# A change to a kernel

A Trainium2 kernel in Tile. Each change is traced through the code before it is run; then its result is given, and at the end why.

## The inputs

From the reference program:

~~~python
D_MODEL = 1024
BATCH = 1
SEQ = 256
DEPTH = 1
GMLP_WIDTH = D_MODEL
GMLP_GROUPS = 4
GMLP_CHUNK = 128
N_HEADS = 8
HEAD_DIM = D_MODEL // N_HEADS
ATTN_WIDTH = N_HEADS * HEAD_DIM
MOBA_BLOCK = 256
MOBA_TOPK = 3
MOBA_QCHUNK = 16
N_EXPERTS = 32
TOP_K = 4
D_EXPERT = D_MODEL
SWIGLU_LIMIT = 7.0
SWIGLU_ALPHA = 1.702
MOE_BLOCK = 256
LN_EPS = 1e-5
DEEPNORM_ALPHA = (2 * DEPTH) ** 0.25
DEEPNORM_BETA = (8 * DEPTH) ** -0.25
IN_SPLITS = (GMLP_WIDTH, GMLP_WIDTH, ATTN_WIDTH, ATTN_WIDTH, ATTN_WIDTH, D_MODEL, D_MODEL)
IN_COLS = sum(IN_SPLITS)
kernel_name = "hybrid_gmlp_moba_moe_deepnorm"
_drawn_inputs = setup_inputs
def setup_inputs(seed: int = 0) -> dict:
    key = jax.random.key(seed)
    ks = jax.random.split(key, 24)
    f32 = jnp.float32
    def nrm(k, shape, scale):
        return jax.random.normal(k, shape, f32) * scale
    D, L, E, F = D_MODEL, DEPTH, N_EXPERTS, D_EXPERT
    C, G = GMLP_CHUNK, GMLP_GROUPS
    return {
        "x": nrm(ks[0], (BATCH, SEQ, D), 1.0),
        "ln_in_g": 1.0 + nrm(ks[1], (D,), 0.02),
        "ln_in_b": nrm(ks[2], (D,), 0.02),
        "w_in": nrm(ks[3], (L, D, IN_COLS), D ** -0.5),
        "gmlp_ln_g": 1.0 + nrm(ks[4], (L, GMLP_WIDTH), 0.02),
        "gmlp_ln_b": nrm(ks[5], (L, GMLP_WIDTH), 0.02),
        "w_spatial": nrm(ks[6], (L, G, C, C), C ** -0.5),
        "b_spatial": 1.0 + nrm(ks[7], (L, G, C), 0.02),
        "w_branch_a": nrm(ks[8], (L, GMLP_WIDTH, D), GMLP_WIDTH ** -0.5),
        "w_branch_b": nrm(ks[9], (L, ATTN_WIDTH, D), ATTN_WIDTH ** -0.5),
        "w_out": nrm(ks[10], (L, D, D), DEEPNORM_BETA * D ** -0.5),
        "ln_mix_g": 1.0 + nrm(ks[11], (L, D), 0.02),
        "ln_mix_b": nrm(ks[12], (L, D), 0.02),
        "w_router": nrm(ks[13], (L, D, E), D ** -0.5),
        "b_router": nrm(ks[14], (L, E), 0.01),
        "w_up": nrm(ks[15], (L, E, D, 2 * F), D ** -0.5),
        "b_up": nrm(ks[16], (L, E, 2 * F), 0.01),
        "w_down": nrm(ks[17], (L, E, F, D), DEEPNORM_BETA * F ** -0.5),
        "b_down": nrm(ks[18], (L, E, D), 0.01),
        "ln_ffn_g": 1.0 + nrm(ks[19], (L, D), 0.02),
        "ln_ffn_b": nrm(ks[20], (L, D), 0.02),
    }
def setup_inputs(seed=0):
    import zlib
    import numpy as np
    out = dict(_drawn_inputs(seed))
    spreads = {}
    factors = {'gmlp_ln_g': 74.075,
     'gmlp_ln_b': 79.767,
     'b_spatial': 58.538,
     'b_router': 3.477,
     'b_up': 8.0,
     'b_down': 8.0,
     'ln_ffn_g': 23.04,
     'ln_ffn_b': 23.807}
    for name, (base, spread) in spreads.items():
        noise = np.random.default_rng([zlib.crc32(name.encode()), seed]).standard_normal(out[name].shape)
        drawn = base * np.exp(spread * noise) if base else spread * noise
        out[name] = __import__('jax').numpy.asarray(drawn.astype(out[name].dtype))
    for name, factor in factors.items():
        out[name] = (out[name] * factor).astype(out[name].dtype)
    return out
~~~

## The kernel

This version passes the check below. Parts that the changes do not touch are left out, as marked.

~~~python
from contextlib import ExitStack
import concourse.bass as bass
import concourse.tile as tile
from concourse import mybir
from concourse._compat import with_exitstack
FT = mybir.dt.float32
FR = mybir.dt.float32r
BF = mybir.dt.bfloat16
I32 = mybir.dt.int32
U32 = mybir.dt.uint32
AF = mybir.ActivationFunctionType
OP = mybir.AluOpType
AX = mybir.AxisListType
PSUM = bass.MemoryType.PSUM
P = 128
D = 1024
T = 2
NC = 8
H = 8
HD = 128
G = 4
# ... lines 22 to 28 stand in the diff
MS = {mybir.EngineType.PE}
STARTS = {mybir.EngineType.PE, mybir.EngineType.DVE, mybir.EngineType.Activation}
TRIPLE = (8, 10, 12)
BLOCKS = [2, 2] + [3 if p in TRIPLE else 2 - p % 2 for p in range(2, NE)]
N2, N3 = 15, 3
GRP = 8
NOV = 32
NB = NE + NOV
EPS = 1e-5
LIMIT = 7.0
# ... lines 39 to 41 left out
def tile_kernel(ctx: ExitStack, tc: tile.TileContext, x, ln_in_g, ln_in_b, w_in, gmlp_ln_g, gmlp_ln_b,
                w_spatial, b_spatial, w_branch_a, w_branch_b, w_out, ln_mix_g, ln_mix_b, w_router,
                b_router, w_up, b_up, w_down, b_down, ln_ffn_g, ln_ffn_b, out):
    nc = tc.nc
    keep = ctx.enter_context(tc.tile_pool(name="keep", bufs=1))
    ringp = ctx.enter_context(tc.tile_pool(name="ring", bufs=1))
    small = ctx.enter_context(tc.tile_pool(name="small", bufs=2))
    s1 = ExitStack()
    bank = {"pool": s1.enter_context(tc.tile_pool(name="psum1", bufs=1, space=PSUM)), "mm": 4, "tp": 2, "at": 2}
    def ps_mm():
        return bank["pool"].tile([P, 512], FT, name="mm", bufs=bank["mm"])
    def ps_tp():
        return bank["pool"].tile([P, 512], FT, name="tp", bufs=bank["tp"])
    def ps_at():
        return bank["pool"].tile([P, 512], FT, name="at", bufs=bank["at"])
    def bcast(src, n):
        return bass.AP(tensor=src.tensor, offset=src.offset, ap=[[0, P], [1, n]])
    x_t = x[0].rearrange("(t p) d -> p t d", p=P)
    out_t = out[0].rearrange("(t p) d -> p t d", p=P)
    R = [ringp.tile([P, 8192], FT, name=f"R{i}") for i in range(4)]
    xn = keep.tile([P, T, D], FT, name="xn")
    acc = keep.tile([P, T, D], FT, name="acc")
    for t in range(T):
        nc.sync.dma_start(xn[:, t], x_t[:, t])
    ident = keep.tile([P, P], FT, name="ident")
    nc.vector.memset(ident, 1.0)
    nc.gpsimd.affine_select(ident, ident, pattern=[[-1, P]], compare_op=OP.is_equal, fill=0.0, base=0,
                            channel_multiplier=1)
    mhalf = keep.tile([P, 1], FT, name="mhalf")
# ... lines 71 to 78 left out
    bup_l = keep.tile([P, 512], FR, name="bup_l")
    def sub(r, lo, shape):
        n = shape[0] * shape[1] if len(shape) == 2 else shape[0]
        v = R[r][:, lo:lo + n]
# ... lines 83 to 86 left out
    G1 = sub(1, 4096, (T, D))
    G2 = sub(1, 6144, (T, D))
    q_s = sub(2, 0, (T, D))
    k_s = sub(2, 2048, (T, D))
    v_s = sub(2, 4096, (T, D))
# ... lines 92 to 97 left out
    va = sub(3, 2048, (T, D))
    ua = sub(3, 4096, (T, D))
    gmlp_gb = sub(3, 6144, (2, D))
    lnin_gb = sub(3, 0, (2, D))
# ... lines 102 to 104 left out
    bs_raw = R[2][:G, 3072:3072 + P]
# ... lines 106 to 109 left out
    names = ["va", "ua", "q", "k", "v", "ga", "A", "gb", "B", "O"]
    n_pieces = 2 * len(mats)
    def load_piece(i):
        src = mats[i // 2][:, (i % 2) * 512:(i % 2) * 512 + 512].rearrange("(c p) n -> p c n", p=P)
        dst = piece_v[i % 3]
        if i == 0:
            for j in range(4):
                nc.sync.dma_start(dst[:, 2 * j:2 * j + 2], src[:, 2 * j:2 * j + 2])
        else:
            nc.sync.dma_start(dst, src)
    wu = w_up[0].rearrange("e (p c) n -> e p (c n)", c=NC)
# ... lines 121 to 160 stand in the diff
    nc.sync.dma_start(ws_raw, w_spatial[0].rearrange("g t s -> t g s"))
    nc.sync.dma_start(bs_raw, b_spatial[0])
    nc.sync.dma_start(gmlp_gb[:, 0], bcast(gmlp_ln_g, D))
    nc.sync.dma_start(gmlp_gb[:, 1], bcast(gmlp_ln_b, D))
    nc.sync.dma_start(lnin_gb[:, 0], bcast(ln_in_g, D))
    nc.sync.dma_start(lnin_gb[:, 1], bcast(ln_in_b, D))
    nc.sync.dma_start(lm[:, 0], ln_mix_g[0].rearrange("(p c) -> p c", c=NC))
    nc.sync.dma_start(lm[:, 1], ln_mix_b[0].rearrange("(p c) -> p c", c=NC))
    nc.sync.dma_start(wr, w_router[0].rearrange("(p c) e -> p c e", c=NC))
    nc.sync.dma_start(rb, bcast(b_router[0], NE))
# ... lines 171 to 175 left out
    hTh = sp1.tile([P, NC, 256], FR, name="hTh")
    hTl = sp1.tile([P, NC, 256], FR, name="hTl")
    yTh = sp1.tile([P, NC, 256], FR, name="yTh")
    yTl = sp1.tile([P, NC, 256], FR, name="yTl")
    def ln_stats(src):
        st = small.tile([P, 2, 6], FT, name="st")
        for j in range(2):
            nc.vector.bn_stats(st[:, j], src[:, j * 512:(j + 1) * 512])
        mv = small.tile([P, 4], FT, name="mv")
        nc.vector.bn_aggr(mv[:, 0:2], st)
        nc.vector.tensor_scalar(mv[:, 2:3], mv[:, 1:2], EPS, None, op0=OP.add)
        nc.gpsimd.tensor_tensor(mv[:, 3:4], mv[:, 2:3], mhalf, op=OP.pow)
        def finish(dst):
            nc.vector.tensor_scalar(dst, src, mv[:, 0:1], mv[:, 3:4], op0=OP.subtract, op1=OP.mult)
        return finish
    def ln_norm(src, dst):
        ln_stats(src)(dst)
    def split_psum(ps, hi, lo):
        nc.scalar.activation(hi, ps, AF.Copy)
        nc.vector.tensor_tensor(lo, ps, hi.bitcast(FT), op=OP.subtract)
    lnc = sp1.tile([P, 2, NC], FT, name="lnc")
    def first_T(j):
        ps = ps_tp() if j < 2 else ps_at()
        for t in range(T):
            for i in range(2):
                c = 2 * j + i
                o = i * 256 + t * P
                nc.tensor.transpose(ps[:, o:o + P], xn[:, t, c * P:(c + 1) * P], ident)
        for i in range(2):
            c = 2 * j + i
            half = ps[:, i * 256:(i + 1) * 256]
            nc.scalar.activation(hTh[:, c], half, AF.Identity, scale=lnc[:, 0, c:c + 1], bias=lnc[:, 1, c:c + 1])
            nc.vector.tensor_scalar(tmp[:, c % 4], half, lnc[:, 0, c:c + 1], lnc[:, 1, c:c + 1], op0=OP.mult, op1=OP.add)
        o = 2 * j % 4
        nc.vector.tensor_tensor(hTl[:, 2 * j:2 * j + 2], tmp[:, o:o + 2], hTh[:, 2 * j:2 * j + 2].bitcast(FT),
                                op=OP.subtract)
# ... lines 212 to 214 left out
    def constants():
        iota = dict(allow_small_or_imprecise_dtypes=True)
        k = {}
        k["iota_e"] = keep.tile([P, NE], FT, name="iota_e")
        nc.gpsimd.iota(k["iota_e"], pattern=[[1, NE]], base=0, channel_multiplier=0, **iota)
        k["iota_s"] = keep.tile([P, 3 * CAP], FT, name="iota_s")
        nc.gpsimd.iota(k["iota_s"], pattern=[[1, 3 * CAP]], base=1, channel_multiplier=0, **iota)
        k["ones"] = keep.tile([P, P], BF, name="ones")
        nc.vector.memset(k["ones"], 1.0)
        k["before"] = keep.tile([P, P], BF, name="before")
        nc.gpsimd.affine_select(k["before"], k["ones"], pattern=[[1, P]], compare_op=OP.is_gt, fill=0.0, base=0,
                                channel_multiplier=-1)
        k["iota_p"] = keep.tile([P, 1], FT, name="iota_p")
        nc.gpsimd.iota(k["iota_p"], pattern=[[0, 1]], base=0, channel_multiplier=1, **iota)
# ... lines 229 to 235 stand in the diff
        k["rev_p"] = keep.tile([NE, 1], FT, name="rev_p")
        nc.gpsimd.iota(k["rev_p"], pattern=[[0, 1]], base=NE - 1, channel_multiplier=-1, **iota)
        k["ranked"] = keep.tile([NE, 1], FT, name="ranked")
        nc.vector.tensor_scalar(k["ranked"], k["iota_p"][:NE], 1.5, None, op0=OP.is_gt)
        k["fixed"] = keep.tile([NE, 1], FT, name="fixed")
        nc.vector.tensor_scalar(k["fixed"], k["iota_p"][:NE], 100.0, None, op0=OP.add)
        nc.vector.scalar_tensor_tensor(k["fixed"], k["iota_p"][:NE], 1.5, k["fixed"], op0=OP.is_lt, op1=OP.mult)
        k["code_of"] = keep.tile([NE, NE], FT, name="code_of")
        nc.gpsimd.iota(k["code_of"][:, 0:2], pattern=[[1, 2]], base=100, channel_multiplier=0, **iota)
        pairs = k["code_of"][:, 2:].rearrange("p (i s) -> p s i", s=2)
        nc.gpsimd.iota(pairs[:, 1], pattern=[[1, N2]], base=N2, channel_multiplier=0, **iota)
        first = (TRIPLE[0] - 2) // 2
        nc.gpsimd.iota(pairs[:, 0, :first], pattern=[[1, first]], base=N2 - first, channel_multiplier=0, **iota)
        nc.gpsimd.iota(pairs[:, 0, first:], pattern=[[1, N2 - first]], base=0, channel_multiplier=0, **iota)
        k["slots"] = keep.tile([NE, 8], FT, name="slots")
        nc.gpsimd.iota(k["slots"], pattern=[[CAP, 8]], base=0, channel_multiplier=0, **iota)
        k["number"] = keep.tile([NE, NOV], FT, name="number")
        nc.gpsimd.iota(k["number"], pattern=[[1, NOV]], base=0, channel_multiplier=0, **iota)
        return k
    def router_prep():
        ps = ps_at()
        for c in range(NC):
            nc.tensor.matmul(ps[:, :NE], lm[:, 1, c:c + 1].to_broadcast([P, P]), wr[:, c], start=c == 0, stop=c == NC - 1)
        nc.vector.tensor_tensor(rb, ps[:, :NE], rb, op=OP.add)
        wrg = wr
        nc.vector.tensor_tensor(wrg, wr, lm[:, 0, :, None].to_broadcast([P, NC, NE]), op=OP.mult)
        return wrg
    def split_bias():
        nc.scalar.activation(bup_h, bup, AF.Copy)
        nc.gpsimd.tensor_tensor(bup_l, bup, bup_h.bitcast(FT), op=OP.subtract)
    def spatial_prep():
        ps = ps_tp()
        for g in range(G):
            nc.tensor.transpose(ps[:, g * P:(g + 1) * P], ws_raw[:, g], ident)
        nc.scalar.activation(wsT, ps.rearrange("p (g s) -> p g s", g=G), AF.Copy)
        ps = ps_tp()
        nc.tensor.transpose(ps[:, :G], bs_raw, ident[:G, :G])
        nc.vector.tensor_copy(bsT, ps[:, :G])
    def to_T(src, dh, dl, halves=(0, 1)):
        for hf in halves:
            for t in range(T):
                ps = ps_tp()
# ... lines 278 to 364 left out
    def split(u):
# ... lines 366 to 370 left out
        lo = sp1.tile([P, 2, 512], FR, name="wlo", bufs=3)
        nc.scalar.activation(hi, w, AF.Copy)
        eng = nc.gpsimd if u in POOL_U else nc.vector
        eng.tensor_tensor(lo, w, hi.bitcast(FT), op=OP.subtract)
        wsplit[u] = (hi, lo)
    def evac(i, ps, ts=range(T)):
# ... lines 377 to 402 left out
    def product(i, first=None):
        a_h, a_l = {"A": (yTh, yTl), "B": (yTh, yTl)}.get(names[i // 2], (hTh, hTl))
        ps = [ps_mm(), ps_mm()]
        for j in range(4):
# ... lines 407 to 410 left out
            hi, lo = wsplit.pop(u)
# ... lines 412 to 421 left out
    with tc.manual_schedule(engines=STARTS):
        ps = ps_at()
        nc.tensor.transpose(ps[:, :2 * NC], lnrow, ident[:2 * NC, :2 * NC])
        nc.scalar.activation(lnc, ps[:, :2 * NC].rearrange("p (a c) -> p a c", a=2), AF.Copy)
# ... lines 426 to 434 left out
    for i in range(n_pieces):
        nm, hf = names[i // 2], i % 2
        ps = product(i) if i else ps0
        if 0 < i < n_pieces - 1:
            evac(i, ps)
        if i == n_pieces - 2:
            z_st = [small.tile([P, 2, 6], FT, name="st") for _ in range(T)]
            for t in range(T):
                nc.vector.bn_stats(z_st[t][:, 0], acc[:, t, :512])
        if i == 0:
            for t in range(T):
                nc.gpsimd.tensor_tensor(acc[:, t], xn[:, t], lnin_gb[:, 0], op=OP.mult)
                nc.gpsimd.tensor_tensor(acc[:, t], acc[:, t], lnin_gb[:, 1], op=OP.add)
            spatial_prep()
            const = constants()
            ones, before = const["ones"], const["before"]
# ... lines 451 to 453 left out
        if i + 3 < n_pieces:
            load_piece(i + 3)
        if nm == "va" and hf == 1:
            gmlp_norm()
        if nm == "q":
            if hf == 0:
                spatial()
            qk_T(q_s, qT, hf)
        if nm == "k":
            qk_T(k_s, kT, hf)
            if hf == 1:
# ... lines 465 to 474 stand in the diff
    def z_scale(t):
        nc.vector.tensor_scalar(mvs[t][:, 2:3], mvs[t][:, 1:2], EPS, None, op0=OP.add)
        nc.gpsimd.tensor_tensor(mvs[t][:, 3:4], mvs[t][:, 2:3], mhalf, op=OP.pow)
    evac(n_pieces - 1, ps, [0])
    nc.vector.bn_stats(z_st[0][:, 1], acc[:, 0, 512:])
    evac(n_pieces - 1, ps, [1])
    nc.vector.bn_aggr(mvs[0][:, 0:2], z_st[0])
    nc.vector.bn_stats(z_st[1][:, 1], acc[:, 1, 512:])
# ... lines 483 to 490 stand in the diff
    def ps_ac():
        return bank["pool"].tile([P, 1024], FT, name="ac", bufs=2)
    sp2 = ctx.enter_context(tc.tile_pool(name="s2", bufs=1, reuse_waits="tile"))
    xT = [sp2.tile([P, NC, GRP * CAP], FT, name=f"xT{i}") for i in range(2)]
    hT2 = xT[1]
    g_bc = sp2.tile([P, D], FT, name="g_bc")
    nc.sync.dma_start(g_bc, bcast(ln_mix_g[0], D))
    low, up = 0, 64
    tables = sp2.tile([P, D + T * P], FT, name="tables")
    gT = tables[:NE + 1, :T * P].rearrange("p (t q) -> p t q", t=T)
    rkT = tables[:NE, T * P:2 * T * P].rearrange("p (t q) -> p t q", t=T)
    bd = tables[up:up + NE + 1, :D]
    gD = tables[up:up + NE + 1, D:].rearrange("p (t q) -> p t q", t=T)
    gates = sp2.tile([P, T, NE + 1], FT, name="gates")
    nc.gpsimd.memset(gates[:, :, NE], ALPHA)
    iota_s, iota_p = const["iota_s"], const["iota_p"]
    def one_hot(dst, n, rank):
        nc.vector.tensor_scalar(dst, iota_s[:, :n], rank, None, op0=OP.is_equal)
    def gather(pt, dst, w, js=range(4)):
        for j in js:
            ps = (ps_tp if j % 2 else ps_at)()
# ... lines 512 to 516 left out
            for i in range(2):
                c = 2 * j + i
                if i:
                    nc.vector.tensor_scalar(dst[:, c, :w], ps[:, i * w:(i + 1) * w], lm[:, 0, c:c + 1],
                                            lm[:, 1, c:c + 1], op0=OP.mult, op1=OP.add)
                else:
                    nc.scalar.activation(dst[:, c, :w], ps[:, i * w:(i + 1) * w], AF.Identity,
                                         scale=lm[:, 0, c:c + 1], bias=lm[:, 1, c:c + 1])
    def weighted(rank, gate, k):
        ptg = sp2.tile([P, T, P], FT, name="ptg", bufs=4)
        for t in range(T):
            nc.vector.tensor_scalar(ptg[:, t].rearrange("p (n s) -> p n s", n=4),
                                    iota_s[:, None, k * CAP:(k + 1) * CAP].to_broadcast([P, 4, CAP]), rank(t), gate(t),
                                    op0=OP.is_equal, op1=OP.mult)
        return ptg
    def spread(ptg):
        ps = ps_tp()
        for t in range(T):
            nc.tensor.transpose(ps[:, t * P:(t + 1) * P], ptg[:, t], ident)
        qt = sp2.tile([P, T, P], FT, name="qt", bufs=4)
        nc.vector.tensor_copy(qt, ps[:, :T * P].rearrange("p (t q) -> p t q", t=T))
        return qt
    def bias_rows(e4):
        at = sp2.tile([P, P], FR, name="rows", bufs=3)
        nc.vector.tensor_scalar(at, const["rows"], e4, None, op0=OP.is_equal)
        return at
# ... lines 543 to 553 stand in the diff
        sg = sp2.tile([2 * CAP, 512], FT, name="sg", bufs=2)
        nc.vector.tensor_scalar(gg, ps[:2 * CAP], LIMIT, None, op0=OP.min)
        nc.scalar.activation(sg, gg, AF.Sigmoid, scale=SW_ALPHA)
        nc.vector.tensor_scalar(act, ps[2 * CAP:], LIMIT, -LIMIT, op0=OP.min, op1=OP.max)
        nc.gpsimd.tensor_tensor(gg, gg, sg, op=OP.mult)
        nc.vector.scalar_tensor_tensor(act, act, 1.0, gg, op0=OP.add, op1=OP.mult)
        return act
    def act_T(act):
        ps = ps_tp()
        v = act.rearrange("p (q c) -> p c q", c=4)
        for c in range(4):
            nc.tensor.transpose(ps[:, c * 2 * CAP:(c + 1) * 2 * CAP], v[:, c], ident[:2 * CAP, :2 * CAP])
# ... lines 566 to 581 stand in the diff
    def scatter(y, qt, to, start, stop):
        for t in range(T):
            for n in range(4):
                s = slice(n * CAP, (n + 1) * CAP)
                nc.tensor.matmul(to[n // 2][:, n % 2, t * 256:(t + 1) * 256], qt[s, t], y[s],
                                 start=start and t == 0, stop=stop and t == T - 1)
    tab = sp2.tile([P, 2 * T + 1, NB], FT, name="tab")
    ids = sp2.tile([P, NB], I32, name="ids")
    left = sp2.tile([P, 1], I32, name="left")
    e4 = sp2.tile([P, NE], FT, name="e4")
    fours = sp2.tile([P, 2], FT, name="fours")
    nc.gpsimd.iota(fours, pattern=[[4, 2]], base=0, channel_multiplier=0, allow_small_or_imprecise_dtypes=True)
    dyn["ids"] = ids
    cm = sp2.tile([NE, 16], FT, name="cm")
    keys = sp2.tile([NE, NE], FT, name="keys")
    perm = sp2.tile([NE, NB], FT, name="perm")
    shift = sp2.tile([NE, NB], FT, name="shift")
    nc.vector.memset(shift[:, :NE], 0.0)
    def place_counts():
        ps = ps_at()
# ... lines 602 to 607 left out
        nc.vector.scalar_tensor_tensor(keys, ps[:NE, :NE], 64.0, const["rev_e"], op0=OP.mult, op1=OP.add)
        nc.vector.memset(keys[:, 0:2], -1.0)
        nc.vector.tensor_scalar(key, count, 64.0, const["rev_p"], op0=OP.mult, op1=OP.add)
        nc.vector.tensor_scalar(keys, keys, key, None, op0=OP.is_gt)
        nc.vector.tensor_reduce(code, keys, axis=AX.X, op=OP.add)
        nc.vector.tensor_scalar(code, code, const["ranked"], const["fixed"], op0=OP.mult, op1=OP.add)
        nc.vector.tensor_scalar(perm[:, :NE], const["code_of"], code, None, op0=OP.is_equal)
        nc.vector.tensor_scalar(cap, code, N2 - 0.5, 1.0, op0=OP.is_lt, op1=OP.add)
        nc.vector.scalar_tensor_tensor(cap, code, N3 - 0.5, cap, op0=OP.is_lt, op1=OP.add)
        nc.vector.scalar_tensor_tensor(cap, code, 99.5, cap, op0=OP.is_gt, op1=OP.add)
        nc.vector.tensor_scalar(cap, cap, float(CAP), None, op0=OP.mult)
        nc.vector.tensor_tensor(over, count, cap, op=OP.subtract)
        nc.vector.tensor_scalar(cm[:, 8:16], const["slots"], over, None, op0=OP.is_lt)
        nc.vector.tensor_reduce(nl, cm[:, 8:16], axis=AX.X, op=OP.add)
        nb = sp2.tile([NE, 1], BF, name="nb")
        nc.vector.tensor_copy(nb, nl)
        return nb
    def place_left(nb):
        ps = ps_at()
        nc.tensor.matmul(ps[:NE, 0:1], before[:NE, :NE], nb, start=True, stop=True)
        nc.tensor.matmul(ps[:, 1:2], ones[:NE], nb, start=True, stop=True)
        cap, nl, lo, hi, at = (cm[:, i:i + 1] for i in (3, 5, 6, 7, 4))
        nc.vector.tensor_copy(left, ps[:, 1:2])
        nc.vector.tensor_copy(lo, ps[:NE, 0:1])
        nc.vector.tensor_tensor(hi, lo, nl, op=OP.add)
        num, pl, sh = const["number"], perm[:, NE:], shift[:, NE:]
        nc.vector.tensor_scalar(pl, num, hi, None, op0=OP.is_lt)
        nc.vector.scalar_tensor_tensor(pl, num, lo, pl, op0=OP.is_ge, op1=OP.mult)
        nc.vector.scalar_tensor_tensor(at, lo, -float(CAP), cap, op0=OP.mult, op1=OP.add)
        nc.vector.tensor_scalar(sh, num, float(CAP), at, op0=OP.mult, op1=OP.add)
        nc.vector.scalar_tensor_tensor(sh, sh, -1.0, pl, op0=OP.mult, op1=OP.mult)
    def turn_tables():
        ps = ps_tp()
        for t in range(T):
            nc.tensor.transpose(ps[:NE + 1, t * P:(t + 1) * P], gates[:, t], ident)
            nc.tensor.transpose(ps[:NE, (T + t) * P:(T + t + 1) * P], rk[:, t], ident)
        pd = ps_at()
        for t in range(T):
            nc.tensor.matmul(pd[up:up + NE + 1, t * P:(t + 1) * P], gates[:, t], ident, start=True, stop=True)
        nc.scalar.activation(gD, pd[up:up + NE + 1, :T * P].rearrange("p (t q) -> p t q", t=T), AF.Copy)
        nc.scalar.activation(gT, ps[:NE + 1, :T * P].rearrange("p (t q) -> p t q", t=T), AF.Copy)
        nc.scalar.activation(rkT, ps[:NE, T * P:2 * T * P].rearrange("p (t q) -> p t q", t=T), AF.Copy)
    def place_table():
# ... lines 651 to 657 stand in the diff
        nc.vector.tensor_copy(tab, ps[:, :(2 * T + 1) * NB].rearrange("p (a b) -> p a b", b=NB))
        nc.vector.tensor_copy(ids, tab[:, 2 * T])
        nc.vector.tensor_scalar(e4, tab[:, 2 * T, :NE], 4.0, None, op0=OP.mult)
    def residual():
        nc.scalar.activation(g_bc, g_bc, AF.Copy, scale=ALPHA)
        for t in range(T):
# ... lines 664 to 677 stand in the diff
    at_col = {p: CAP * sum(BLOCKS[q] for q in ps if q < p) for ps in groups for p in ps}
    width = [CAP * sum(BLOCKS[q] for q in ps) for ps in groups]
    pts = {}
    def col(p, t, what):
        if p < 2:
            return (rk, gates)[what][:, t, p:p + 1]
        return tab[:, what * T + t, p:p + 1]
    def masks(g):
        pts[g] = sp2.tile([P, T, GRP * CAP], FT, name="pt", bufs=2)
        for p in groups[g]:
            for t in range(T):
                n = BLOCKS[p] * CAP
                one_hot(pts[g][:, t, at_col[p]:at_col[p] + n], n, col(p, t, 0))
    def gather_group(g, js=range(4)):
        if g not in pts:
            masks(g)
        gather(pts[g], xT[g % 2], width[g], js)
    clock = [0]
    pend = []
    def tick(summing=False):
        clock[0] += 1
        if pend and pend[0][0] <= clock[0] and not (summing and pend[0][2]):
# ... lines 700 to 752 stand in the diff
    zn = xn
    def warm(n, ps):
        for _ in range(n):
            nc.tensor.matmul(ps.rearrange("p (a q) -> p a q", a=4), ones, ones[:, None, :].to_broadcast([P, 4, P]),
                             start=True, stop=True)
    def turn_z(t, wide):
        halves = [(ps_at if t else ps_tp)(), wide[:, t * 512:(t + 1) * 512]]
        for j in range(2):
            for i in range(4):
                c = 4 * j + i
                nc.tensor.transpose(halves[j][:, i * P:(i + 1) * P], zn[:, t, c * P:(c + 1) * P], ident)
            dst = hT2[:, 4 * j:4 * j + 4, t * P:(t + 1) * P]
            src = halves[j].rearrange("p (c q) -> p c q", c=4)
            if j and t:
                nc.vector.tensor_copy(dst, src)
            else:
                nc.scalar.activation(dst, src, AF.Copy)
    def pick(t, ps):
        for c in range(NC):
            nc.tensor.matmul(ps[:, :NE], hT2[:, c, t * P:(t + 1) * P], wrg[:, c], start=c == 0, stop=c == NC - 1)
        lg = sp2.tile([P, NE], FT, name="lg", bufs=2)
        nc.vector.tensor_tensor(lg, ps[:, :NE], rb, op=OP.add)
        v8 = sp2.tile([P, 8], FT, name="v8", bufs=2)
        nc.vector.max(v8, lg)
        i8 = sp2.tile([P, 8], U32, name="i8", bufs=2)
        nc.vector.max_index(i8, v8, lg)
        i4 = sp2.tile([P, TOPK], FT, name="i4", bufs=2)
        nc.vector.tensor_copy(i4, i8[:, :TOPK])
        eq = sp2.tile([P, NE, TOPK], FT, name="eq", bufs=1)
        nc.vector.tensor_tensor(eq, const["iota_e"][:, :, None].to_broadcast([P, NE, TOPK]),
                                i4[:, None, :].to_broadcast([P, NE, TOPK]), op=OP.is_equal)
        with nc.allow_low_precision(reason="zeros and ones"):
            nc.vector.tensor_reduce(maskb[:, t], eq, axis=AX.X, op=OP.add)
        return ps, lg, v8
    start_up((0, 0))
    for t in range(T):
        nc.vector.tensor_scalar(zn[:, t].rearrange("p (c q) -> p q c", c=NC),
                                acc[:, t].rearrange("p (q c) -> p q c", c=NC), mvs[t][:, 0:1], mvs[t][:, 3:4],
                                op0=OP.subtract, op1=OP.mult)
    spare = ps_ac()
# ... lines 793 to 795 left out
    both = ps_ac()
    picks = [pick(t, both[:, t * 512:(t + 1) * 512]) for t in range(T)]
    nc.sync.dma_start(bd[:NE], b_down[0])
    nc.sync.dma_start(bd[NE:], ln_mix_b)
    idle = ps_ac()[:, :512]
    warm(W2, idle)
    for t in range(T):
        ps = picks[t][0][:, NE:2 * NE]
# ... lines 804 to 806 left out
        nc.vector.scalar_tensor_tensor(rk[:, t], ps, 1.0, maskb[:, t], op0=OP.add, op1=OP.mult)
    warm(W3, idle)
    gather_group(0, range(2))
    for t in range(T):
        _, lg, v8 = picks[t]
        nv = sp2.tile([P, 4], FT, name="nv", bufs=2)
        nc.vector.tensor_scalar(nv[:, 0:1], v8[:, 0:1], -1.0, None, op0=OP.mult)
        ex = sp2.tile([P, NE], FT, name="ex", bufs=1)
        nc.scalar.activation(ex, lg, AF.Exp, bias=nv[:, 0:1])
        nc.vector.scalar_tensor_tensor(ex, ex, 1.0, maskb[:, t], op0=OP.mult, op1=OP.mult, accum_out=nv[:, 1:2])
# ... lines 817 to 888 stand in the diff
        idx = sp2.tile([P, 1], I32, name="idx")
# ... lines 890 to 925 stand in the diff
        'w_branch_b', 'w_out', 'ln_mix_g', 'ln_mix_b', 'w_router', 'b_router', 'w_up', 'b_up', 'w_down', 'b_down',
        'ln_ffn_g', 'ln_ffn_b']
_OUTS = [((1, 256, 1024), 'float32')]
def kernel(**inputs):
    import numpy as _np
    import concourse.bacc as _bacc
    import concourse.tile as _tile
    from concourse import mybir as _mybir
    from concourse.bass_utils import run_bass_kernel_spmd as _run
    nc = _bacc.Bacc("TRN2", target_bir_lowering=False, num_devices=1, dynamic_dma_scratch_size=1024)
    arrays, args = {}, []
    for name in _INS:
        a = _np.ascontiguousarray(inputs[name])
        arrays[f"in_{name}_dram"] = a
        args.append(nc.dram_tensor(f"in_{name}_dram", a.shape, _mybir.dt.from_np(a.dtype), kind="ExternalInput").ap())
    for i, (shape, dtype) in enumerate(_OUTS):
        dt = _mybir.dt.from_np(_np.dtype(dtype))
        args.append(nc.dram_tensor(f"out_{i}_dram", shape, dt, kind="ExternalOutput").ap())
# ... lines 944 to 948 left out
~~~

## The check

Each version is built for the chip and then run in the instruction-level simulator with its race detector on. The run must end, and the outputs must be finite and agree with the reference within bounds. A version can fail by a data race, a semaphore race, a deadlock, NaN or inf, wrong values, a read of memory that it has not written, or a refusal by the build. The simulator fills memory that was never written with NaN and refuses most reads of bytes that still belong to an earlier tile. Tile gives a tile its slot at its first write; tiles of one tag take their slots in the order in which the code first writes them, while other ready work may be reordered; a deadlock over slots is found when the kernel is built.

## Change 1, to the kernel above

~~~diff
--- before.py
+++ after.py
@@ -22,7 +22,6 @@
 NE = 32
 TOPK = 4
 CAP = 32
-CUTS = {4: 4, 5: 2, 6: 2, 7: 2}
 LATE = 30
 W1, W2, W3 = 3, 6, 4
 POOL_U = (0, 1, 3)
@@ -121,40 +120,37 @@
     wd = w_down[0].rearrange("e (h p c) n -> e p h (c n)", h=2, c=NC // 2)
     steps = []
     for p in range(NE):
-        steps += [("a", p)] + ([("d", p - 1)] if p else []) + [("b", p)]
-    steps.append(("d", NE - 1))
-    order = [(p, k) for k, p in steps]
-    i = order.index((2, "a"))
-    order[i:i + 2] = [order[i + 1], order[i]]
+        before_it = [("d", p - 1)] if p and p < NE - 1 else []
+        steps += before_it + [("a", p)] if BLOCKS[p] > 2 else [("a", p)] + before_it
+        steps.append(("b", p))
+    steps += [("d", NE - 2), ("d", NE - 1)]
+    order = [(p, k + h) for k, p in steps for h in "01"]
+    i = order.index((2, "a0"))
+    order[i:i + 4] = order[i + 2:i + 4] + order[i:i + 2]
     ring = {}
     expert_at = {0: 0, 1: 1}
     dyn = {}
+    def half(slot):
+        return R[slot // 2][:, slot % 2 * 4096:slot % 2 * 4096 + 4096]
     def load_next(slot):
         if len(ring) == len(order):
             return
         p, k = order[len(ring)]
-        cuts = CUTS.get(len(ring), 4 if len(ring) >= len(order) - 2 else 1)
         ring[p, k] = slot
         if p not in expert_at:
             expert_at[p] = nc.values_load(dyn["ids"][0:1, p:p + 1], engines=[mybir.EngineType.SP], min_val=0,
                                           max_val=NE - 1)
-        e = expert_at[p]
-        if k == "d":
-            row = wd[e] if isinstance(e, int) else wd[bass.ds(e, 1)].rearrange("o p h n -> (o p) h n")
-            dst = R[slot].rearrange("p (h n) -> p h n", h=2)
-            if cuts > 1:
-                for h in range(2):
-                    for j in range(cuts // 2):
-                        w = 8192 // cuts
-                        nc.sync.dma_start(dst[:, h, j * w:(j + 1) * w], row[:, h, j * w:(j + 1) * w])
-            else:
-                nc.sync.dma_start(dst, row)
-            return
-        row = wu[e] if isinstance(e, int) else wu[bass.ds(e, 1)].rearrange("o p n -> (o p) n")
-        src = row[:, 0:8192] if k == "a" else row[:, 8192:16384]
-        w = 8192 // cuts
+        e, h = expert_at[p], int(k[1])
+        if k[0] == "d":
+            src = wd[e][:, h] if isinstance(e, int) else wd[bass.ds(e, 1)].rearrange("o p h n -> (o p) h n")[:, h]
+        else:
+            src = wu[e] if isinstance(e, int) else wu[bass.ds(e, 1)].rearrange("o p n -> (o p) n")
+            lo = 8192 * (k[0] == "b") + 4096 * h
+            src = src[:, lo:lo + 4096]
+        cuts = 4 if len(ring) == len(order) else 1
+        w = 4096 // cuts
         for j in range(cuts):
-            nc.sync.dma_start(R[slot][:, j * w:(j + 1) * w], src[:, j * w:(j + 1) * w])
+            nc.sync.dma_start(half(slot)[:, j * w:(j + 1) * w], src[:, j * w:(j + 1) * w])
     for i in range(3):
         load_piece(i)
     sp1 = s1.enter_context(tc.tile_pool(name="s1", bufs=1))
@@ -229,7 +225,7 @@
         k["rows"] = keep.tile([P, P], FT, name="rows_of")
         nc.gpsimd.iota(k["rows"].rearrange("p (n s) -> p n s", n=4), pattern=[[-1, 4], [0, CAP]], base=0,
                        channel_multiplier=1, **iota)
-        k["onesf"] = keep.tile([NE, P], FT, name="onesf")
+        k["onesf"] = keep.tile([2 * NE, P], FT, name="onesf")
         nc.vector.memset(k["onesf"], 1.0)
         k["rev_e"] = keep.tile([NE, NE], FT, name="rev_e")
         nc.gpsimd.iota(k["rev_e"], pattern=[[-1, NE]], base=NE - 1, channel_multiplier=0, **iota)
@@ -465,10 +461,13 @@
                 scores()
         if nm == "A" and hf == 1:
             attend()
-            load_next(2)
-            load_next(3)
+            for slot in (4, 5, 6, 7):
+                load_next(slot)
         if nm == "B":
             to_T(G1, hTh, hTl, (hf,))
+        if i >= n_pieces - 3:
+            for slot in ((2, 3), (0,), (1,))[i - n_pieces + 3]:
+                load_next(slot)
     chain = ExitStack()
     chain.enter_context(tc.manual_schedule(engines=STARTS))
     mvs = [small.tile([P, 4], FT, name="mv") for _ in range(T)]
@@ -483,8 +482,6 @@
     z_scale(0)
     nc.vector.bn_aggr(mvs[1][:, 0:2], z_st[1])
     z_scale(1)
-    load_next(0)
-    load_next(1)
     s1.close()
     bank.update(pool=ctx.enter_context(tc.tile_pool(name="psum2", bufs=1, space=PSUM, reuse_waits="tile")), mm=2, tp=1,
                 at=1)
@@ -543,11 +540,10 @@
     def up_bias(ps, at):
         nc.tensor.matmul(ps, at, bup_h, start=True, stop=False)
         nc.tensor.matmul(ps, at, bup_l, start=False, stop=False)
-    def up_quad(ps, w, xs, c, last):
-        v = w.rearrange("p (c n) -> p c n", c=4)
+    def up_quad(ps, w, xs, c):
         for n in range(4):
-            nc.tensor.matmul(ps[n * CAP:(n + 1) * CAP], xs[:, c], v[:, c % 4, n * 512:(n + 1) * 512], start=False,
-                             stop=last)
+            o = c % 2 * 2048 + n * 512
+            nc.tensor.matmul(ps[n * CAP:(n + 1) * CAP], xs[:, c], w[:, o:o + 512], start=False, stop=c == NC - 1)
     def swiglu(ps):
         act = sp2.tile([2 * CAP, 512], FT, name="act", bufs=4)
         gg = sp2.tile([2 * CAP, 512], FT, name="gg", bufs=2)
@@ -566,16 +562,15 @@
         at = sp2.tile([P, 4, 2, CAP], FT, name="actT", bufs=4)
         nc.vector.tensor_copy(at, ps[:, :8 * CAP].rearrange("p (c h s) -> p c h s", c=4, h=2))
         return at
-    def down(at, w, tick=None):
-        py = ps_at()
-        v = w.rearrange("p (h c n) -> p h c n", h=2, c=4)
-        for i in range(NC):
-            h, c = i // 4, i % 4
+    def down_half(py, at, w, h, tick=None):
+        for c in range(4):
             for n in range(4):
-                nc.tensor.matmul(py[n * CAP:(n + 1) * CAP, :256], at[:, c, h], v[:, h, c, n * 256:(n + 1) * 256],
-                                 start=i == 0, stop=i == NC - 1)
-            if tick and i % 2:
-                tick(True)
+                o = c * D + n * 256
+                nc.tensor.matmul(py[n * CAP:(n + 1) * CAP, :256], at[:, c, h], w[:, o:o + 256],
+                                 start=h == 0 and c == 0, stop=h == 1 and c == 3)
+            if tick and c % 2:
+                tick()
+    def y_of(py):
         y = sp2.tile([P, 256], FT, name="y", bufs=3)
         nc.scalar.activation(y, py[:, :256], AF.Copy)
         return y
@@ -651,7 +646,7 @@
         ps = ps_at()
         for t in range(T):
             nc.tensor.matmul(ps[:, t * NB:(t + 1) * NB], rkT[:, t], perm, start=True, stop=False)
-            nc.tensor.matmul(ps[:, t * NB:(t + 1) * NB], const["onesf"], shift, start=False, stop=True)
+            nc.tensor.matmul(ps[:, t * NB:(t + 1) * NB], const["onesf"][:NE], shift, start=False, stop=True)
             nc.tensor.matmul(ps[:, (T + t) * NB:(T + t + 1) * NB], gT[:NE, t], perm, start=True, stop=True)
         nc.tensor.matmul(ps[:, 2 * T * NB:(2 * T + 1) * NB], iota_p[:NE].to_broadcast([NE, P]), perm, start=True,
                          stop=True)
@@ -664,14 +659,20 @@
             nc.gpsimd.tensor_tensor(acc[:, t].rearrange("p (q c) -> p q c", c=NC),
                                     zn[:, t].rearrange("p (c q) -> p q c", c=NC),
                                     g_bc.rearrange("p (q c) -> p q c", c=NC), op=OP.mult)
-    def add_biases():
-        for t in range(T):
-            for n in range(4):
-                nc.tensor.matmul(yacc[n // 2][:, n % 2, t * 256:(t + 1) * 256], gD[:, t], bd[:, n * 256:(n + 1) * 256],
-                                 start=False, stop=False)
-    groups = [[0, 1]]
-    for p in range(2, NE):
-        if len(groups) == 1 or sum(BLOCKS[q] for q in groups[-1]) + BLOCKS[p] > GRP:
+    def add_residual(t):
+        for n in range(4):
+            to = yacc[n // 2][:, n % 2, t * 256:(t + 1) * 256]
+            nc.tensor.matmul(to, gD[:, t], bd[:, n * 256:(n + 1) * 256], start=False, stop=False)
+            nc.tensor.matmul(to, ident, acc[:, t, n * 256:(n + 1) * 256], start=False, stop=False)
+    def last_norm():
+        for a in range(2):
+            for j in range(2):
+                ps = ps_tp()
+                nc.tensor.matmul(ps, const["onesf"][32 * a:32 * a + 1], g_bc[32 * a:32 * a + 1, j * 512:(j + 1) * 512], start=True, stop=True)
+                nc.scalar.activation(gb[:, a, j * 512:(j + 1) * 512], ps, AF.Copy)
+    groups = [[0, 1], [2]]
+    for p in range(3, NE):
+        if len(groups) == 2 or sum(BLOCKS[q] for q in groups[-1]) + BLOCKS[p] > GRP:
             groups.append([])
         groups[-1].append(p)
     group_of = {p: g for g, ps in enumerate(groups) for p in ps}
@@ -700,53 +701,62 @@
             pend.pop(0)[1]()
     def later(wait, f, bank=False):
         pend.append((clock[0] + wait, f, bank))
-    ups, acts, actTs, ptgs, qts = {}, {}, {}, {}, {}
+    ups, acts, actTs, qts = {}, {}, {}, {}
     def xs_of(u):
         p, k = u
         o = at_col[p] + k * CAP
         return xT[group_of[p] % 2][:, :, o:o + CAP]
     rows = {}
-    def start_up(u):
+    def start_up(u, other=False):
         p = u[0]
         if p not in rows:
             rows[p] = bias_rows((fours if p < 2 else e4)[:, p:p + 1])
-        ups[u] = ps_mm()
+        ups[u] = (ps_at if other else ps_mm)()
         up_bias(ups[u], rows[p])
-    def up_half(u, half):
-        w = R[ring[u[0], "ab"[half]]]
-        for c in range(4 * half, 4 * half + 4):
-            up_quad(ups[u], w, xs_of(u), c, c == NC - 1)
-            tick()
+    def up_part(us, i):
+        w = half(ring[us[0][0], ("a0", "a1", "b0", "b1")[i]])
+        for u in us:
+            for c in (2 * i, 2 * i + 1):
+                up_quad(ups[u], w, xs_of(u), c)
+                tick()
     def turn(u):
-        p, k = u
         actTs[u] = act_T(acts.pop(u))
-        qts[u] = spread(ptgs.pop(u))
     def end_up(u):
-        p, k = u
-        ptgs[u] = weighted(lambda t: col(p, t, 0), lambda t: col(p, t, 1), k)
-        up_half(u, 1)
         acts[u] = swiglu(ups.pop(u))
         later(5, lambda: turn(u))
     LAST = (NE - 1, BLOCKS[NE - 1] - 1)
-    def step(kind, p):
+    def weigh(u):
+        p, k = u
+        qts[u] = spread(weighted(lambda t: col(p, t, 0), lambda t: col(p, t, 1), k))
+    def step(kind, p, free):
         blocks = [(p, k) for k in range(BLOCKS[p])]
         if kind == "a":
-            for u in blocks[:2]:
+            for u in blocks:
                 if u not in ups:
-                    start_up(u)
-                up_half(u, 0)
+                    start_up(u, u[1] == 2)
+            for i in range(2):
+                up_part(blocks, i)
+                free(p, ("a0", "a1")[i])
         elif kind == "b":
-            for u in blocks[:2]:
+            up_part(blocks, 2)
+            free(p, "b0")
+            for u in blocks:
+                up_part([u], 3)
                 end_up(u)
-            for u in blocks[2:]:
-                start_up(u)
-                up_half(u, 0)
-                end_up(u)
+            free(p, "b1")
+            for u in blocks:
+                later(1, lambda u=u: weigh(u))
         else:
             for u in blocks:
-                while u not in qts:
+                while u not in qts or u not in actTs:
                     pend.pop(0)[1]()
-                y = down(actTs.pop(u), R[ring[p, "d"]], tick)
+            for u in blocks:
+                py = ps_at()
+                for h in range(2):
+                    down_half(py, actTs[u], half(ring[p, f"d{h}"]), h, lambda: tick(True))
+                    if u == blocks[-1]:
+                        free(p, f"d{h}")
+                y = y_of(py)
                 later(2, lambda u=u, y=y: scatter(y, qts.pop(u), yacc, u == (0, 0), False))
     maskb = sp2.tile([P, T, NE], BF, name="maskb")
     rk = sp2.tile([P, T, NE], FT, name="rk")
@@ -817,72 +827,74 @@
         nc.vector.reciprocal(nv[:, 2:3], nv[:, 1:2])
         nc.vector.tensor_scalar(gates[:, t, :NE], ex, nv[:, 2:3], None, op0=OP.mult)
     start_up((0, 1))
-    up_half((0, 0), 0)
+    first = [(0, 0), (0, 1)]
+    up_part(first[:1], 0)
     nb = place_counts()
-    up_half((0, 1), 0)
+    up_part(first[1:], 0)
+    for u in first:
+        up_part([u], 1)
     gather_group(0, range(2, 4))
     chain.close()
     residual()
     yacc = [ps_ac().rearrange("p (n q) -> p n q", n=2) for _ in range(2)]
+    gb = xT[len(groups) % 2].rearrange("p c q -> p (c q)").rearrange("p (a d) -> p a d", a=2)
+    j_of = {g: list(range(4)) if g else [] for g in range(len(groups))}
     with tc.manual_schedule(engines=MS):
-        load_next(ring[0, "a"])
+        def free(p, k):
+            load_next(ring[p, k])
+        def fetch(g):
+            if g < len(groups):
+                masks(g)
+                for j in range(4):
+                    later(1, lambda: gather_group(g, [j_of[g].pop(0)]), True)
+        free(0, "a0")
+        free(0, "a1")
+        nc.sync.dma_start(g_bc[0:1], ln_ffn_g)
+        nc.sync.dma_start(g_bc[32:33], ln_ffn_b)
         later(1, lambda: place_left(nb), True)
         later(2, turn_tables, True)
         later(6, place_table, True)
-        for i, (kind, p) in enumerate(steps[:-1]):
-            if i:
-                step(kind, p)
+        for kind, p in steps[1:-1]:
+            while kind == "a" and j_of[group_of[p]]:
+                pend.pop(0)[1]()
+            step(kind, p, free)
             if kind == "b":
                 if p == 0:
                     while place_table in [f for _, f, _ in pend]:
                         pend.pop(0)[1]()
-                if BLOCKS[p] > 2:
-                    load_next(ring[p, "a"])
-                load_next(ring[p, "b"])
-            elif kind == "d" or i and BLOCKS[p] < 3:
-                load_next(ring[p, kind])
-            if kind == "a" and p == LATE:
-                later(0, add_biases)
-            g = group_of[p]
-            if kind == "b" and p == groups[g][0] and g + 1 < len(groups):
-                masks(g + 1)
-                for j in range(4):
-                    later(1, lambda g=g, j=j: gather_group(g + 1, [j]), True)
+                    fetch(1)
+                g = group_of[p]
+                if p == groups[g][-1]:
+                    fetch(g + 2)
+                if p == LATE:
+                    for t in range(T):
+                        later(1, lambda t=t: add_residual(t))
+                if p == groups[-2][-1]:
+                    later(1, last_norm)
         while pend:
             pend.pop(0)[1]()
-    f_st = sp2.tile([P, T, 2, 6], FT, name="f_st")
-    f_mv = sp2.tile([P, T, 5], FT, name="f_mv")
+    f_st = sp2.tile([P, T, 4, 6], FT, name="f_st")
+    f_mv = sp2.tile([P, T, 4], FT, name="f_mv")
     def half_stats(t, j):
-        nc.vector.bn_stats(f_st[:, t, j], acc[:, t, j * 512:(j + 1) * 512])
+        for n in range(2):
+            nc.vector.bn_stats(f_st[:, t, 2 * j + n], yacc[j][:, n, t * 256:(t + 1) * 256])
     def row_stats(t):
         m = f_mv[:, t]
         nc.vector.bn_aggr(m[:, 0:2], f_st[:, t])
         nc.vector.tensor_scalar(m[:, 2:3], m[:, 1:2], EPS, None, op0=OP.add)
         nc.gpsimd.tensor_tensor(m[:, 3:4], m[:, 2:3], mhalf, op=OP.pow)
-    def minus_mean():
-        m = f_mv[:, 0]
-        nc.vector.scalar_tensor_tensor(m[:, 4:5], m[:, 0:1], -1.0, m[:, 3:4], op0=OP.mult, op1=OP.mult)
-    def add_up(t, j, to):
-        a = acc[:, t, j * 512:(j + 1) * 512]
-        nc.vector.tensor_tensor(a.rearrange("p (n q) -> p n q", n=2), to[j][:, :, t * 256:(t + 1) * 256],
-                                a.rearrange("p (n q) -> p n q", n=2), op=OP.add)
-    def close(y, qt, to, start):
-        scatter(y, qt, to, start, True)
+    def stats():
         for t in range(T):
             for j in range(2):
-                add_up(t, j, to)
                 half_stats(t, j)
             row_stats(t)
-        minus_mean()
     with tc.manual_schedule(engines=STARTS):
-        y = down(actTs.pop(LAST), R[ring[LAST[0], "d"]])
-        close(y, qts.pop(LAST), yacc, False)
-    keep_slot = ring[NE - 1, "a"]
-    gb = R[keep_slot][:, :2 * D].rearrange("p (a d) -> p a d", a=2)
-    nc.sync.dma_start(gb[:, 0], bcast(ln_ffn_g[0], D))
-    nc.sync.dma_start(gb[:, 1], bcast(ln_ffn_b[0], D))
+        py = ps_at()
+        for h in range(2):
+            down_half(py, actTs[LAST], half(ring[LAST[0], f"d{h}"]), h)
+        scatter(y_of(py), qts.pop(LAST), yacc, False, True)
+        stats()
     n_left = nc.values_load(left[0:1, 0:1], min_val=0, max_val=NOV)
-    ra, rbb, rd = [R[r] for r in range(4) if r != keep_slot]
     with tc.For_i(0, n_left) as i:
         cur = sp2.tile([P, 2 * T + 1, 1], FT, name="cur")
         nc.vector.tensor_copy(cur, tab[:, :, bass.ds(i + NE, 1)])
@@ -890,36 +902,46 @@
         nc.vector.tensor_copy(idx, cur[:, 2 * T])
         e = nc.values_load(idx[0:1, 0:1], engines=[mybir.EngineType.SP], min_val=0, max_val=NE - 1)
         up_e = wu[bass.ds(e, 1)].rearrange("o p n -> (o p) n")
-        nc.sync.dma_start(ra, up_e[:, 0:8192])
-        nc.sync.dma_start(rbb, up_e[:, 8192:16384])
-        nc.sync.dma_start(rd.rearrange("p (h n) -> p h n", h=2), wd[bass.ds(e, 1)].rearrange("o p h n -> (o p) h n"))
+        nc.sync.dma_start(R[0], up_e[:, 0:8192])
+        nc.sync.dma_start(R[1], up_e[:, 8192:16384])
+        nc.sync.dma_start(R[2].rearrange("p (h n) -> p h n", h=2), wd[bass.ds(e, 1)].rearrange("o p h n -> (o p) h n"))
         four = sp2.tile([P, 1], FT, name="four")
         nc.vector.tensor_scalar(four, cur[:, 2 * T], 4.0, None, op0=OP.mult)
         pt = sp2.tile([P, T, CAP], FT, name="ptl")
         for t in range(T):
             one_hot(pt[:, t], CAP, cur[:, t])
-        xs = xT[0][:, :, :CAP]
+        xs = xT[(len(groups) - 1) % 2][:, :, :CAP]
         gather(pt, xs, CAP)
         ps = ps_mm()
         up_bias(ps, bias_rows(four))
         for c in range(NC):
-            up_quad(ps, ra if c < 4 else rbb, xs, c, c == NC - 1)
+            up_quad(ps, half(c // 2), xs, c)
         at = act_T(swiglu(ps))
         qt = spread(weighted(lambda t: cur[:, t], lambda t: cur[:, T + t], 0))
-        y = down(at, rd)
-        close(y, qt, [ps_ac().rearrange("p (n q) -> p n q", n=2) for _ in range(2)], True)
+        py = ps_at()
+        for h in range(2):
+            down_half(py, at, half(4 + h), h)
+        y = y_of(py)
+        for j in range(2):
+            to = [ps_mm(), ps_mm()]
+            for i in range(2):
+                s = slice((2 * j + i) * CAP, (2 * j + i + 1) * CAP)
+                for t in range(T):
+                    nc.tensor.matmul(to[i][:, t * 256:(t + 1) * 256], qt[s, t], y[s], start=True, stop=True)
+            for i in range(2):
+                nc.vector.tensor_copy(acc[:, 0, :512], to[i])
+                nc.vector.tensor_tensor(yacc[j][:, i], yacc[j][:, i], acc[:, 0, :512], op=OP.add)
+        stats()
     with tc.manual_schedule(engines={mybir.EngineType.DVE, mybir.EngineType.Activation}):
-        for t, j in ((0, 1), (0, 0), (1, 0), (1, 1)):
-            m = f_mv[:, t]
-            cols = slice(j * 512, (j + 1) * 512)
-            a = acc[:, t, cols]
-            if (t, j) == (0, 1):
-                nc.scalar.activation(a, a, AF.Identity, scale=m[:, 3:4], bias=m[:, 4:5])
-                nc.gpsimd.tensor_tensor(a, a, gb[:, 0, cols], op=OP.mult)
-                nc.gpsimd.tensor_tensor(a, a, gb[:, 1, cols], op=OP.add)
-                nc.scalar.dma_start(out_t[:, t, cols], a)
-            else:
-                nc.vector.scalar_tensor_tensor(a, a, m[:, 0:1], gb[:, 0, cols], op0=OP.subtract, op1=OP.mult)
+        for t in range(T):
+            for j in range(2):
+                m = f_mv[:, t]
+                cols = slice(j * 512, (j + 1) * 512)
+                a = acc[:, t, cols]
+                nc.vector.scalar_tensor_tensor(a.rearrange("p (n q) -> p n q", n=2),
+                                               yacc[j][:, :, t * 256:(t + 1) * 256], m[:, 0:1],
+                                               gb[:, 0, cols].rearrange("p (n q) -> p n q", n=2), op0=OP.subtract,
+                                               op1=OP.mult)
                 nc.vector.scalar_tensor_tensor(a, a, m[:, 3:4], gb[:, 1, cols], op0=OP.mult, op1=OP.add)
                 nc.sync.dma_start(out_t[:, t, cols], a)
 _INS = ['x', 'ln_in_g', 'ln_in_b', 'w_in', 'gmlp_ln_g', 'gmlp_ln_b', 'w_spatial', 'b_spatial', 'w_branch_a',
~~~

### Trace

1. The hunks, in order:
- CUTS goes.
- Loads become half-tiles: eight slots in R, `order` in halves, `half(slot)`.
- `onesf` grows to 64 rows.
- Preloads become slots 4..7, then 2,3, then 0, then 1.
- `up_quad` indexes a half. `down` splits into `down_half` and `y_of`.
- `onesf` is sliced to `[:NE]` in place_table.
- add_residual and last_norm are new. Groups start `[[0, 1], [2]]`.
- `start_up` gains `other`, taking the "at" tag. `weigh` becomes deferred work. `step` frees slots itself.
- The main loop gains `fetch` and `j_of`. Statistics come from yacc. The leftover loop and the final norm are rewritten.

2. Ring order. The first loads are a0 and b0 halves (4), a of expert 1 (2), d of expert 0 (2): eight loads for slots 4,5,6,7,2,3,0,1. `order[i:i + 4] = order[i + 2:i + 4] + order[i:i + 2]` puts d of 1 (indices 10,11) ahead of a of 2 (12,13). Execution runs a2, d1, b2. By a2 ten halves have been freed (a0, b0, a1, d0, b1, two each), so 18 are loaded and indices 10 to 13 are present. At the tail, d30 and d31 follow b31, the same order as the loads. No KeyError arises.

3. Are the expert ids written before `values_load` on `dyn["ids"]`? The first dynamic expert is 2, at index 12. Two frees before the loop reach index 9, and the b0 frees reach 11. Index 12 is loaded by `free(1, "a0")`, after the loop `while place_table in [...]` has emitted place_table. The read follows its write.

4. Preload overlap. At i = 17 (B, second half), `to_T(G1, ...)` precedes `load_next` of slots 2,3. Slot 3 covers R[1] columns 4096 to 8191, which hold G1 and G2. The other readers of those columns and the piece views are in left-out lines, so nothing is concluded from them.

5. Half layouts. `up_quad`: chunk c is at `c % 2 * 2048` in a 4096-wide half; parts 0..3 hold chunks (0,1),(2,3),(4,5),(6,7). `down_half`: `o = c * D + n * 256`, with c up to 3, ends at 4096. Both fit.

6. Groups. BLOCKS is 2 for 0 and 1, 3 for 8, 10 and 12, otherwise 2 for even and 1 for odd. From 3: [3..7] sums to 7, and adding 8 would make 10. Then [8..11]=8, [12..15]=7, [16..20]=8, [21..25]=7, [26..30]=8, [31]=1. That makes nine groups. `gb` is xT[1]. Group 7 (26..30) uses xT[1] and group 8 uses xT[0]. last_norm is queued after b of 30, when xT[1] has had its last weight-product reader; the leftover loop gathers into xT[8 % 2] = xT[0]. gb survives.

7. last_norm operands: lhsT `onesf[32a:32a+1]` is [1,128], rhs is [1,512] at the same partition 0 or 32, and the output is one bank. onesf has 64 rows, all set by memset; g_bc rows 0 and 32 are rewritten by DMA after residual's reads. The Trainium skill puts row tiles at 0/32/64/96, which fits.

8. PSUM slots after s1 closes: mm 2, tp 1, at 1, and ac 2 tiles of two banks: 8 banks in all. The new line is `ups[u] = (ps_at if other else ps_mm)()`, called as `start_up(u, u[1] == 2)`. So for p = 8, 10, 12 the third block holds the only "at" slot from its first bias matmul in step a until swiglu in step b. Does anything take `ps_at` meanwhile?

9. `up_part` calls `tick()` after each `up_quad`, with summing False. `tick` pops the head of pend if due, and its bank flag stops it only when `summing` is true. gather does `ps = (ps_tp if j % 2 else ps_at)()`, so j = 0 wants "at". Is a gather at the head during a8?

10. Run it. Expert 7 ends group 2, so steps near there are a7, d6, b7, then d7, a8 (since `BLOCKS[8] > 2` puts before_it first). In b7, end_up queues turn(7,0), then weigh(7,0) is queued, then `fetch(4)` runs: masks(4), and four gathers with wait 1 and bank True. The queue tail is turn, weigh, g0, g1, g2, g3.

11. d7: `while u not in qts or u not in actTs` pops turn and weigh, then stops. g0 is now the head. The four ticks in down_half go through `lambda: tick(True)`, and g0's bank flag is True, so none of them pops it; they only advance the clock, making g0 overdue. scatter(7,0) is appended behind the gathers.

12. a8: the guard `while kind == "a" and j_of[group_of[p]]` looks at group 3, whose four gathers were queued after b2 and stand, at FIFO order, certainly ahead of group 4's. Whether or not any remain, it flushes group 3 only; group 4's entries stay. Then start_up runs for (8,0) and (8,1) on "mm" and for (8,2) on "at", where `up_bias` writes. The first `up_quad` of (8,0) is followed by `tick()`, which pops g0: `j_of[4].pop(0)` is 0, so it takes a new "at" tile.

13. Can the second "at" tile wait harmlessly? Its first write is a PE matmul, and it needs the release of the (8,2) tile. That tile is released after `swiglu(ups.pop((8, 2)))`, which reads sums from PE matmuls of a8 and b8 written later in the code. The loop stands under `manual_schedule(engines=MS)` with MS = {PE}, so PE keeps code order: the gather matmul stands ahead of the matmuls it waits for. With bufs of 1 this is a closed cycle, independent of timing and data.

14. Could the earlier arrangement explain it away? The removed code ran `blocks[2:]` in step b after the first two, through `ps_mm()`, so no "at" tile was held across ticks. Nothing in the new guard replaces that protection: flushing concerns the current group, while the dangerous gathers belong to the group two ahead.

15. Remaining places. In `stats`, VectorE reads one PSUM tensor per `bn_stats`. The final `scalar_tensor_tensor` has yacc as its only PSUM tensor input, with gb in SBUF. In the leftover loop, `tensor_tensor(yacc, yacc, acc)` also has one PSUM input and writes fp32. `weighted` keeps bufs=4 and is consumed at once by spread. These are legal.

16. Weighing: one fault was found, and it is certain on every schedule. The first triple expert holds the single "at" bank while the first tick emits a gather needing it, with PE order fixed. It is met when slots are assigned, before any value is computed. Forecast: the build reports a deadlock over the "at" slot.

Verdict before the run: it deadlocks (chance of passing: 4 in 100).

### Result

The version deadlocked.

~~~text
DeadlockException: Deadlock detected!
Tile pt_5370 (needed by I-5371, InstTensorScalarPtr from kernel.py::505) is waiting for a slot of tag 'pt' (without tag= or offset=, a tile's tag is its name) of pool 's2' (bufs=2); all of that tag's slots are held by pt_3635, pt_4552.
Tile ptg_4361 (needed by I-4362, InstTensorScalarPtr from kernel.py::525) is waiting for a slot of tag 'ptg' (without tag= or offset=, a tile's tag is its name) of pool 's2' (bufs=4); all of that tag's slots are held by ptg_3921, ptg_3929, ptg_3937, ptg_4119.
Tile rows_4615 (needed by I-4616, InstTensorScalarPtr from kernel.py::538) is waiting for a slot of tag 'rows' (without tag= or offset=, a tile's tag is its name) of pool 's2' (bufs=3); all of that tag's slots are held by rows_3867, rows_4164, rows_4307.
Tile at_3711 (needed by I-3712, InstMatmult from kernel.py::512) is waiting for a slot of tag 'at' (without tag= or offset=, a tile's tag is its name) of pool 'psum2' (bufs=1); all of that tag's slots are held by at_3704.
If the tiles on a line above must be live at the same time, raise bufs= for their tag or give some of them another tag.
  line 966, in kernel: with _tile.TileContext(nc) as tc:
~~~

## Trying a fix

Steps 12 and 13 found it. at_3704 is the tile of (8, 2); two bias matmuls and four of `up_quad` later, the first `tick()` takes at_3711 for group 4's gather, I-3712. The pt, ptg and rows lines are backlog behind the stuck PE.

~~~diff
--- before.py
+++ after.py
@@ -719,5 +719,5 @@
             for c in (2 * i, 2 * i + 1):
                 up_quad(ups[u], w, xs_of(u), c)
-                tick()
+                tick((us[0][0], 2) in ups)
     def turn(u):
         actTs[u] = act_T(acts.pop(u))
~~~

While `(p, 2)` is in `ups`, a due gather stays at the head of `pend`, so no second "at" tile is asked for. The four ticks of a9 or a13 then drain the delayed gathers, before d8 or d12. Work waits longer behind them: at most 3 of 4 act and qt slots fill. The main risk is a value or overlap fault that the build error hid, above all in the preloads beside left-out lines. Chance of passing: 83 in 100.

The patched version passed the check.

The run confirms that the (8, 2) hold was the fault and that no other one stopped this check; the patched version was not run on a chip. It cures the cycle: bank entries wait while `(p, 2)` is in `ups`. It gives up emitting gathers between the products of steps a and b of a triple expert, and entries queued behind them wait too.

## Why change 1 failed

The rule, from the message and the code: an only slot cannot be asked for by an instruction that stands, on an engine kept in code order, ahead of those that its release waits for. Before the change third blocks went through `ps_mm()` in step b. The "at" tile held across ticks was `py` of `down`, and there `tick(True)` kept bank entries back.

On a chip. The build stops while the instructions are being ordered, so no program exists and nothing reaches a chip.

The trace in hindsight. The forecast was right, and step 12 decided it.

Step 14 is false in "so no "at" tile was held across ticks": the removed `down` took `py = ps_at()` and called `tick(True)` while it was held. What protected it was the `summing` flag, the guard that the repair now uses while a third block is in `ups`. Its "the group two ahead" is also wrong for a8: the guard there looks at group 3, and the dangerous gathers belong to group 4, the next one; they are two ahead only of group 2, whose end queued them. The part on third blocks through `ps_mm()` is correct.

The ring order, groups and bank total recount correctly. Step 4 left its doubt on left-out lines. The patched version, which has the same preload lines, settles that doubt for the simulator only.

To carry over. When a change gives a long-lived accumulator a tag with one PSUM slot, list every deferred job that can be emitted before its release on an engine kept in code order, and check that each one taking that tag is held back.
